# Reassignment of PSUM banks 5, 6 and 7 among the stages of the interleaved Fox attention, with new semaphore waits

A Trainium2 kernel in raw Bass, reviewed for correctness before it was run.

## The reference

~~~python
import math
import jax
import jax.numpy as jnp
from jax import lax
import numpy as np
D_MODEL = 2048
BATCH = 1
SEQ = 256
DEPTH = 2
CHUNK = 64
Q_BLOCK = 128
N_MIXERS = 2
RMS_EPS = 1e-6
NEG_INF = -1e30
MLA_HEADS = 16
MLA_Q_RANK = 512
MLA_KV_RANK = 512
MLA_NOPE = 128
MLA_ROPE = 64
MLA_V = 128
MLA_QK = MLA_NOPE + MLA_ROPE
MLA_IN = MLA_Q_RANK + MLA_KV_RANK + MLA_ROPE
ROPE_THETA = 10000.0
FOX_HEADS = 16
FOX_HEAD_DIM = D_MODEL // FOX_HEADS
FOX_IN = 4 * D_MODEL + FOX_HEADS
PEER_HEADS = 8
PEER_N_KEYS = 128
PEER_N_EXPERTS = PEER_N_KEYS * PEER_N_KEYS
PEER_D_KEY = 256
PEER_D_HALF = PEER_D_KEY // 2
PEER_TOPK = 16
PEER_TOKEN_BLOCK = 128
kernel_name = 'hybrid_mla_fox_peer_streaming_encoder'
def rms_norm(x, g):
    xf = x.astype(jnp.float32)
    y = xf * lax.rsqrt(jnp.mean(xf * xf, axis=-1, keepdims=True) + RMS_EPS)
    return (y * g.astype(jnp.float32)).astype(x.dtype)
def rotate(x, cos, sin):
    x1, x2 = jnp.split(x, 2, axis=-1)
    return jnp.concatenate([x1 * cos - x2 * sin, x2 * cos + x1 * sin], axis=-1)
def blocked_attention(q, k, v, scale, chunk_causal, log_decay=None):
    seq = q.shape[1]
    outs = []
    for qb in range(seq // Q_BLOCK):
        q0 = qb * Q_BLOCK
        q1 = q0 + Q_BLOCK
        logits = jnp.einsum('bqhd,bkhd->bhqk', q[:, q0:q1], k[:, :q1]).astype(jnp.float32) * scale
        t = jnp.arange(q0, q1)[:, None]
        s = jnp.arange(q1)[None, :]
        if chunk_causal:
            allowed = (s // CHUNK) <= (t // CHUNK)
        else:
            allowed = s <= t
        if log_decay is not None:
            logits = logits + (log_decay[:, :, q0:q1, None] - log_decay[:, :, None, :q1])
        logits = jnp.where(allowed, logits, NEG_INF)
        p = jax.nn.softmax(logits, axis=-1).astype(v.dtype)
        outs.append(jnp.einsum('bhqk,bkhd->bqhd', p, v[:, :q1]))
    return jnp.concatenate(outs, axis=1)
def mla_mixer(h, cos, sin, w_in, g_qa, w_qb, g_kva, w_kvb, g_q, g_k, w_o):
    b, s, _ = h.shape
    z = h @ w_in
    c_q, c_kv, k_rope = jnp.split(z, [MLA_Q_RANK, MLA_Q_RANK + MLA_KV_RANK], axis=-1)
    q = (rms_norm(c_q, g_qa) @ w_qb).reshape(b, s, MLA_HEADS, MLA_QK)
    kv = (rms_norm(c_kv, g_kva) @ w_kvb).reshape(b, s, MLA_HEADS, MLA_NOPE + MLA_V)
    k_nope, v = jnp.split(kv, [MLA_NOPE], axis=-1)
    k_rope = jnp.broadcast_to(k_rope[:, :, None, :], (b, s, MLA_HEADS, MLA_ROPE))
    k = jnp.concatenate([k_nope, k_rope], axis=-1)
    q = rms_norm(q, g_q)
    k = rms_norm(k, g_k)
    q = jnp.concatenate([q[..., :MLA_NOPE], rotate(q[..., MLA_NOPE:], cos, sin)], axis=-1)
    k = jnp.concatenate([k[..., :MLA_NOPE], rotate(k[..., MLA_NOPE:], cos, sin)], axis=-1)
    o = blocked_attention(q, k, v, 1.0 / math.sqrt(MLA_QK), chunk_causal=True)
    return o.reshape(b, s, MLA_HEADS * MLA_V) @ w_o
def fox_mixer(h, w_in, b_f, g_q, g_k, w_o):
    b, s, _ = h.shape
    z = h @ w_in
    q, k, v, gate, f_logit = jnp.split(z, [D_MODEL, 2 * D_MODEL, 3 * D_MODEL, 4 * D_MODEL], axis=-1)
    q = rms_norm(q.reshape(b, s, FOX_HEADS, FOX_HEAD_DIM), g_q)
    k = rms_norm(k.reshape(b, s, FOX_HEADS, FOX_HEAD_DIM), g_k)
    v = v.reshape(b, s, FOX_HEADS, FOX_HEAD_DIM)
    log_f = jax.nn.log_sigmoid((f_logit + b_f).astype(jnp.float32))
    c = jnp.cumsum(log_f, axis=1).transpose(0, 2, 1)
    o = blocked_attention(q, k, v, 1.0 / math.sqrt(FOX_HEAD_DIM), chunk_causal=False, log_decay=c)
    o = o.reshape(b, s, D_MODEL) * jax.nn.sigmoid(gate)
    return o @ w_o
def peer_ffn(h, w_q, sub_keys, u, v):
    b, s, d = h.shape
    t = b * s
    x = h.reshape(t, d)
    q = (x @ w_q).reshape(t, PEER_HEADS, 2, PEER_D_HALF)
    scores = jnp.einsum('thcd,cnd->thcn', q, sub_keys).astype(jnp.float32)
    top_s, top_i = lax.top_k(scores, PEER_TOPK)
    cand_s = top_s[..., 0, :, None] + top_s[..., 1, None, :]
    cand_i = top_i[..., 0, :, None] * PEER_N_KEYS + top_i[..., 1, None, :]
    cand_s = cand_s.reshape(t, PEER_HEADS, PEER_TOPK * PEER_TOPK)
    cand_i = cand_i.reshape(t, PEER_HEADS, PEER_TOPK * PEER_TOPK)
    best_s, pos = lax.top_k(cand_s, PEER_TOPK)
    idx = jnp.take_along_axis(cand_i, pos, axis=-1)
    g = jax.nn.softmax(best_s, axis=-1).astype(h.dtype)
    n_sel = PEER_HEADS * PEER_TOPK
    n_blk = t // PEER_TOKEN_BLOCK
    xb = x.reshape(n_blk, PEER_TOKEN_BLOCK, d)
    ib = idx.reshape(n_blk, PEER_TOKEN_BLOCK, n_sel)
    gb = g.reshape(n_blk, PEER_TOKEN_BLOCK, n_sel)
    def one_block(args):
        x_blk, i_blk, g_blk = args
        u_sel = u[i_blk]
        a = jax.nn.gelu(jnp.einsum('tkd,td->tk', u_sel, x_blk), approximate=False) * g_blk
        return jnp.einsum('tk,tkd->td', a, v[i_blk])
    out = lax.map(one_block, (xb, ib, gb))
    return out.reshape(b, s, d)
def setup_inputs(seed: int = 0) -> dict:
    key = jax.random.key(seed)
    ks = jax.random.split(key, 24)
    f32 = jnp.float32
    n_a = (DEPTH + N_MIXERS - 1) // N_MIXERS
    n_b = DEPTH // N_MIXERS
    def nrm(k, shape, scale):
        return jax.random.normal(k, shape, f32) * scale
    def gain(k, shape):
        return 1.0 + 0.02 * jax.random.normal(k, shape, f32)
    x = jax.random.normal(ks[0], (BATCH, SEQ, D_MODEL), f32)
    start = jax.random.randint(ks[1], (BATCH, 1), 0, 8 * SEQ, dtype=jnp.int32)
    positions = (start + jnp.arange(SEQ, dtype=jnp.int32)[None, :]).astype(jnp.int32)
    fox_b_f = jnp.linspace(1.0, 6.0, FOX_HEADS, dtype=f32)[None, :] + 0.1 * jax.random.normal(ks[15], (n_b, FOX_HEADS), f32)
    return {
        'x': x,
        'positions': positions,
        'norm_mix_g': gain(ks[2], (DEPTH, D_MODEL)),
        'norm_ffn_g': gain(ks[3], (DEPTH, D_MODEL)),
        'mla_w_in': nrm(ks[4], (n_a, D_MODEL, MLA_IN), D_MODEL ** -0.5),
        'mla_g_qa': gain(ks[5], (n_a, MLA_Q_RANK)),
        'mla_w_qb': nrm(ks[6], (n_a, MLA_Q_RANK, MLA_HEADS * MLA_QK), MLA_Q_RANK ** -0.5),
        'mla_g_kva': gain(ks[7], (n_a, MLA_KV_RANK)),
        'mla_w_kvb': nrm(ks[8], (n_a, MLA_KV_RANK, MLA_HEADS * (MLA_NOPE + MLA_V)), MLA_KV_RANK ** -0.5),
        'mla_g_q': gain(ks[9], (n_a, MLA_QK)),
        'mla_g_k': gain(ks[10], (n_a, MLA_QK)),
        'mla_w_o': nrm(ks[11], (n_a, MLA_HEADS * MLA_V, D_MODEL), (MLA_HEADS * MLA_V) ** -0.5),
        'fox_w_in': nrm(ks[12], (n_b, D_MODEL, FOX_IN), D_MODEL ** -0.5),
        'fox_b_f': fox_b_f,
        'fox_g_q': gain(ks[13], (n_b, FOX_HEAD_DIM)),
        'fox_g_k': gain(ks[14], (n_b, FOX_HEAD_DIM)),
        'fox_w_o': nrm(ks[16], (n_b, D_MODEL, D_MODEL), D_MODEL ** -0.5),
        'peer_w_q': nrm(ks[17], (DEPTH, D_MODEL, PEER_HEADS * PEER_D_KEY), D_MODEL ** -0.5),
        'peer_sub_keys': nrm(ks[18], (DEPTH, 2, PEER_N_KEYS, PEER_D_HALF), PEER_D_HALF ** -0.5),
        'peer_u': nrm(ks[19], (DEPTH, PEER_N_EXPERTS, D_MODEL), D_MODEL ** -0.5),
        'peer_v': nrm(ks[20], (DEPTH, PEER_N_EXPERTS, D_MODEL), PEER_HEADS ** -0.5),
    }
def reference(x, positions, norm_mix_g, norm_ffn_g, mla_w_in, mla_g_qa, mla_w_qb, mla_g_kva, mla_w_kvb, mla_g_q, mla_g_k, mla_w_o, fox_w_in, fox_b_f, fox_g_q, fox_g_k, fox_w_o, peer_w_q, peer_sub_keys, peer_u, peer_v):
    inv_freq = ROPE_THETA ** (-jnp.arange(0, MLA_ROPE, 2, dtype=jnp.float32) / MLA_ROPE)
    ang = positions.astype(jnp.float32)[..., None] * inv_freq
    cos = jnp.cos(ang)[:, :, None, :].astype(x.dtype)
    sin = jnp.sin(ang)[:, :, None, :].astype(x.dtype)
    for i in range(DEPTH):
        j = i // N_MIXERS
        h = rms_norm(x, norm_mix_g[i])
        if i % N_MIXERS == 0:
            y = mla_mixer(h, cos, sin, mla_w_in[j], mla_g_qa[j], mla_w_qb[j], mla_g_kva[j], mla_w_kvb[j], mla_g_q[j], mla_g_k[j], mla_w_o[j])
        else:
            y = fox_mixer(h, fox_w_in[j], fox_b_f[j], fox_g_q[j], fox_g_k[j], fox_w_o[j])
        x = x + y
        h = rms_norm(x, norm_ffn_g[i])
        x = x + peer_ffn(h, peer_w_q[i], peer_sub_keys[i], peer_u[i], peer_v[i])
    return x
_drawn_inputs = setup_inputs
def setup_inputs(seed=0):
    import zlib
    import numpy as np
    out = dict(_drawn_inputs(seed))
    spreads = {}
    factors = {'mla_g_qa': 2.809, 'mla_g_q': 2.806, 'mla_g_k': 2.916, 'fox_g_q': 5.53, 'fox_g_k': 5.787}
    for name, (base, spread) in spreads.items():
        noise = np.random.default_rng([zlib.crc32(name.encode()), seed]).standard_normal(out[name].shape)
        drawn = base * np.exp(spread * noise) if base else spread * noise
        out[name] = jnp.asarray(drawn.astype(out[name].dtype))
    for name, factor in factors.items():
        out[name] = (out[name] * factor).astype(out[name].dtype)
    return out
~~~

## The kernel before

This version failed with a data race:

~~~text
PsumBankConflict: PSUM bank conflict (core 0): PE WRITE(psum) and the earlier DVE READ(psum) both use PSUM bank 6, partitions 0-31, and nothing orders them: the earlier instruction is DVE instruction #1297 and engine PE is only synchronized with DVE instructions through #1295. Two engines may not access one 2048-byte PSUM bank within the same 32-partition quadrant at the same time, reads included and whether or not their bytes overlap (here partitions 0-127 on DVE and 0-127 on PE): the bank is one single-ported RAM per partition and the hardware does not arbitrate. On trn2 the NEFF runs to completion and NRT reports TRAINIUM_NC_ERROR_TYPE_PSUM_COLLISION (NRT_EXEC_COMPLETED_WITH_ERR, code 1004), a colliding read can return corrupted data and a colliding Activation or DVE write is mostly dropped; measured for every pairing of a PE write, an Activation read or write and a DVE read or write in one block, clean across quadrants and across banks. Order the two with a semaphore wait, or put them on different banks. (neuron-cc's scheduler fences such pairs, in a pass concourse does not run; Tile serializes the accesses to each PSUM bank.)
[cut]
~~~

Parts that the change does not touch are left out, as marked.

~~~python
from contextlib import ExitStack
import numpy as np
import concourse.bass as bass
from concourse import mybir
ALU = mybir.AluOpType
ACT = mybir.ActivationFunctionType
AX_X = mybir.AxisListType.X
F32 = mybir.dt.float32
I32 = mybir.dt.int32
U32 = mybir.dt.uint32
F32R = mybir.dt.float32r
P = 128
NB = 2
T = NB * P
D = 2048
KC = D // P
TILE = 512
CHUNK = 64
EPS = 1e-6
MASKED = -1e30
LOWEST = -3.0e38
Q_RANK = KV_RANK = 512
RC = Q_RANK // P
NOPE, ROPE, VDIM = 128, 64, 128
HALF = ROPE // 2
MLA_QK = NOPE + ROPE
HEADS = 16
HD = 128
PHEADS, KEYS, TOPK = 8, 128, 16
RING = 4
SLOTS = TOPK
TWO_PI = 6.283185307179586
ROUND_MAGIC = 12582912.0
PI_A, PI_B, PI_C = 6.28125, 1.93500518798828125e-3, 3.0199159819567e-7
PI_SAFE = 3.1415925
ROPE_THETA = 10000.0
MATCH_AT = 8
CHOOSE_AT = 10
COPY_Q_AT = 4
LEAD = 1
UNIT = SLOTS
WINDOW = PHEADS * SLOTS
UNITS = 2 * NB * PHEADS
PE_BANKS = 3
PE_COLS = PE_BANKS * TILE
STAGES = 4
MIX_AT = 1
IN_AT = 6
GROUP = 16
HEAD_AT = 14
OUT_AT = IN_AT + 4 * GROUP
LAST_OUT_AT = 83
FFN_AT = 91
PQ_AT = 96
OUT_ORDER = [(t, q) for t in range(3) for q in range(3)] + [(t, 3) for t in range(3)] + [(3, q) for q in range(4)]
# ... lines 56 to 82 left out
def hybrid_encoder(nc, x, positions, norm_mix_g, norm_ffn_g, mla_w_in, mla_g_qa, mla_w_qb, mla_g_kva,
                   mla_w_kvb, mla_g_q, mla_g_k, mla_w_o, fox_w_in, fox_b_f, fox_g_q, fox_g_k, fox_w_o,
                   peer_w_q, peer_sub_keys, peer_u, peer_v, inv_freq, out):
    with ExitStack() as ctx:
        def sb(name, shape, dt=F32):
            return ctx.enter_context(nc.sbuf_tensor(name, shape, dt))
# ... lines 89 to 93 left out
        def sem(name):
            return ctx.enter_context(nc.semaphore(name))
# ... lines 96 to 215 left out
        psum = ctx.enter_context(nc.psum_tensor("psum", [P, 8, TILE], F32))
# ... lines 217 to 305 left out
        W_MLA = 0
        W_PQ0 = W_MLA + 2 * 8
        S_IN = 0
        S_O0 = S_IN + 3
        G_IN = 0
        G_MLA = G_IN + 3
        G_O0 = G_MLA + 2 * 8
        mla = Attn(0, 2, 2, W_MLA, G_MLA)
        S_O, G_O = (S_O0,), (G_O0,)
# ... lines 315 to 317 left out
        M_MIX, M_IN, M_OUT, M_FFN, M_PQ = 0, 1, 65, 81, 82
        LOADS = 98
# ... lines 320 to 340 left out
        N_CONST = 9
        N_SMALL = 13
        block = ctx.enter_context(nc.Block())
        @block.sync
        def _(sp):
            def load_tile(half, number, parts):
                sp.wait_ge(w_used[half], number + 1)
                assert len(parts) == 4
                for dst, src in parts:
                    sp.dma_start(dst, src).then_inc(w_full[half], 16)
            def quarters(half, w, cols, n):
                step = w.shape[1] // 4
                return [(wbuf[:, half, q * step:(q + 1) * step, 0:n], w[:, q * step:(q + 1) * step, cols])
# ... lines 354 to 358 left out
            load_gains(0, norm_mix_g[0:1, :])
            def load_quarters(n, i, w, cols, width=TILE, free=False):
                for q in range(4):
                    if not free:
                        if q < 3:
                            sp.wait_ge(unit_used, 3 * (n + 2 * i - 1) + q + 1)
                        else:
                            half, number = psum_tile_before(n, i)
                            sp.wait_ge(g_full[half], 2 * number + 2)
                    sp.dma_start(values(q, width), w[:, 4 * q:4 * q + 4, cols]).then_inc(unit_full[q], 16)
            def all_used(n):
                half, number = psum_tile(n)
# ... lines 371 to 516 left out
        def _(pe):
# ... lines 518 to 588 left out
            def attention(at, g):
# ... lines 590 to 628 left out
                def out_transposes(j):
                    at.og_done.done(pe, g, j)
                    at.ot_done.done(pe, g, j, back=2)
                    if j + 2 < nj:
                        at.masked.done(pe, g, j + 2)
                    transpose(ot_bank(j % 2), og[:, j % 2, :]).then_inc(at.ot_full.sem, 1)
                def one(step):
                    for lag, stage in enumerate((logits, probs_transposes, values, out_transposes)):
# ... lines 637 to 661 left out
            def mla_groups():
                for e in (mla.t_full, mla.s_full, mla.pt_full, mla.o_full, mla.ot_full):
                    e.credit(pe)
                pe.wait_ge(lat_done, 4)
                run(mla_products(0))
                with pe.Fori(0, mla.groups - 1) as g:
                    for kind in range(2):
                        qk_transposes(mla, g, kind)
                    steps, pieces = attention(mla, g), mla_products(g + 1)
                    for i in range(max(len(steps), len(pieces))):
                        run(steps[i:i + 1])
                        run(pieces[i:i + 1])
# ... lines 674 to 738 left out
            def b_transposes(b, ffn, quads):
# ... lines 740 to 746 left out
                if ffn and quads[0] == 0:
                    pe.wait_ge(out_added, 4 * (b + 1))
                for q in quads:
                    for c in range(4):
                        k = 4 * q + c
                        last = transpose(psum[:, 3 + q, c * P:(c + 1) * P], normed[:, b, k * P:(k + 1) * P])
                    last.then_inc(bt_full, 1)
            def forget(b, q):
                if q == 0:
                    pe.wait_ge(bt_done, 8 * b + 4)
                    pe.wait_ge(forget_loaded, 16)
                for k in range(4 * q, 4 * q + 4):
                    last = pe.matmul(psum[:, 7, 0:HEADS], b_xT[:, k, :], w_forget[:, k, :],
                                     start=k == 0, stop=k == KC - 1)
                if q == 3:
                    last.then_inc(forget_full, 1)
            def decays(b):
                pe.wait_ge(forget_log, b + 1)
                if b:
                    pe.matmul(psum[0:HEADS, 7, 0:P], fl[:, 4, :], upto[:, P:T], start=True, stop=False)
                pe.matmul(psum[0:HEADS, 7, 0:P], fl[:, 4 + b, :], upto[:, 0:P], start=not b,
                          stop=True).then_inc(decay_full, 1)
            def gemm_quarter(job, m, q, bank, src):
                r, turn = stage_of(job, m)
                pe.wait_ge(stage_full[r], 16 * (turn + 1))
                for c in range(4):
                    k = 4 * q + c
                    last = pe.matmul(psum[:, bank, :], src[:, k, :], stage[:, r, c, :], start=k == 0, stop=k == KC - 1)
                last.then_inc(stage_used, 1)
            def in_quarter(b, i, q):
                if q == 0 and i < 2:
                    pe.wait_ge(bt_done, 8 * b + 4)
                elif q == 0:
                    pe.wait_ge(in_evac, 16 * b + i - 1)
                gemm_quarter(b, M_IN + 4 * i + q, q, 3 + i % 2, b_xT)
            def qk_turned(b, g, kind):
                number = 8 * b + 2 * g + kind
                pe.wait_ge(qk_normed, number + 1)
                if number % 8:
                    pe.wait_ge(qk_copied, number)
                else:
                    pe.wait_ge(bt_done, 8 * b + 4)
                src = (bq, bk)[kind]
                for c in range(4):
                    last = transpose(psum[:, 5, c * P:(c + 1) * P], src[:, c * P:(c + 1) * P])
                last.then_inc(qk_full, 1)
            def logits(b, h):
                number, j = HEADS * b + h, h % 4
                pe.wait_ge(qk_copied, 8 * b + 2 * (h // 4) + 2)
                pe.wait_ge(decay_ready, b + 1)
                if h:
                    pe.wait_ge(s_masked, number)
                else:
                    pe.wait_ge(bt_done, 8 * b + 4)
                for k in range(b + 1):
                    dst = psum[:, 6, k * P:(k + 1) * P]
                    keys = past_kT[:, h, :] if k == 0 else b_kT[:, j, :]
                    pe.matmul(dst, b_qT[:, j, :], keys, start=True, stop=False)
                    last = pe.matmul(dst, ident[0:HEADS, h:h + 1].broadcast_to([HEADS, P]),
                                     decayT[0:HEADS, k * P:(k + 1) * P], start=False, stop=True)
                last.then_inc(s_full, 1)
            def probs_turned(b, h):
                number = HEADS * b + h
                pe.wait_ge(s_exp, number + 1)
                if number:
                    pe.wait_ge(pt_done, number)
                for k in range(b + 1):
                    last = transpose(psum[:, 6, (2 + k) * P:(3 + k) * P], b_probs[:, k * P:(k + 1) * P])
                last.then_inc(pt_full, 1)
            def weighted(b, h):
                number, j = HEADS * b + h, h % 4
                pe.wait_ge(pt_done, number + 1)
                if number:
                    pe.wait_ge(og_done, number)
                pe.wait_ge(in_evac, 16 * b + 4 * (h // 4) + 3)
                for k in range(b + 1):
                    v = past_v[:, h * P:(h + 1) * P] if k == 0 else b_v[:, j * P:(j + 1) * P]
                    last = pe.matmul(psum[:, 7, 0:P], b_probsT[:, k, :], v, start=k == 0, stop=k == b)
                last.then_inc(o_full, 1)
            def out_turned(b, h):
                number = HEADS * b + h
                pe.wait_ge(og_done, number + 1)
                if number:
                    pe.wait_ge(ot_done, number)
                transpose(psum[:, 7, P:2 * P], b_og[:, :]).then_inc(ot_full, 1)
            def out_quarter(b, m):
                t, q = OUT_ORDER[m]
                if q == 0:
                    if t < 2:
                        pe.wait_ge(in_evac, 16 * b + 15 + t)
                    elif t == 2:
                        pe.wait_ge(qk_copied, 8 * b + 8)
                    else:
                        pe.wait_ge(out_added, 4 * b + 1)
                pe.wait_ge(ot_done, HEADS * b + 4 * q + 4)
                gemm_quarter(b, M_OUT + m, q, (3, 4, 5, 3)[t], b_attnT)
            def pq_quarter(b, i, q):
                if q == 0 and i < 2:
                    pe.wait_ge(bt_done, 8 * b + 8)
                elif q == 0:
                    pe.wait_ge(pq_evac, 4 * b + i - 1)
                gemm_quarter(b, M_PQ + 4 * i + q, q, 3 + i % 2, b_xT)
            def pq_turned(b, i):
                number = 4 * b + i
                pe.wait_ge(pq_evac, number + 1)
                if i:
                    pe.wait_ge(pqt_done, number)
                for c in range(4):
                    last = transpose(psum[:, 5, c * P:(c + 1) * P], bq[:, c * P:(c + 1) * P])
                last.then_inc(pqt_full, 1)
            def pq_scores(b, i):
                number = 4 * b + i
                pe.wait_ge(pqt_done, number + 1)
                if i:
                    pe.wait_ge(score_done, number)
                for c in range(4):
                    last = pe.matmul(psum[:, 6, c * KEYS:(c + 1) * KEYS], b_qT[:, c, :], keysT[:, 2 + c % 2, :],
                                     start=True, stop=True)
                last.then_inc(score_full, 1)
            def job(b, at):
                if MIX_AT + 2 <= at < MIX_AT + 4:
                    b_transposes(b, 0, range(2 * (at - MIX_AT - 2), 2 * (at - MIX_AT - 1)))
                if IN_AT <= at < IN_AT + 4:
                    forget(b, at - IN_AT)
                if at == IN_AT + 7:
                    decays(b)
                for h in range(HEADS):
                    lag = at - (IN_AT + GROUP * (h // 4) + HEAD_AT + 2 * (h % 4))
                    if lag == 0:
# ... lines 876 to 922 left out
        def _(act):
# ... lines 924 to 946 left out
            def copy_transposed(p, b):
                for q in range(4):
# ... lines 949 to 951 left out
                    nc.scalar.activation(dst, psum[:, bank, :].rearrange("p (k t) -> p k t", k=4),
                                         ACT.Copy).then_inc(ht_done, 1)
            def high_parts(n, width=TILE, qs=range(4)):
                for q in qs:
                    act.wait_ge(unit_full[q], 16 * (n + 1))
                    nc.scalar.activation(quarter(w_high, q, width), values(q, width), ACT.Copy).then_inc(unit_high, 1)
            def out_projection(at):
                at.ot_done.done(act, at.groups - 1, at.ot_done.n - 1)
                for c in range(4):
                    nc.scalar.activation(other[:, 4 * c:4 * c + 4, :], attnT[:, 4 * c:4 * c + 4, :],
                                         ACT.Copy).then_inc(attn_high, 1)
                for t in range(1, 4):
                    high_parts(S_O[at.layer] + t)
            def copy_out(gt, b, dst, n, func=ACT.Copy):
                gh, gn = gt
                act.wait_ge(g_full[gh], 2 * gn + b + 1)
                nc.scalar.activation(dst, gbank(gh, b)[:, 0:n], func).then_inc(evac[gh], 1)
            def latent():
# ... lines 970 to 980 left out
                for t in range(2):
                    for b in range(NB):
                        act.wait_ge(lat_full, 2 * t + b + 1)
                        nc.scalar.activation((cqT, ckvT)[t][:, :, b * P:(b + 1) * P],
                                             sbank(b)[:, 0:RC * P].rearrange("p (c t) -> p c t", c=RC),
                                             ACT.Copy).then_inc(lat_done, 1)
            def roots(at, g, kind):
                at.ss_ready.done(act, g, kind)
# ... lines 989 to 1006 left out
            def attention_steps(at, g, between=None):
# ... lines 1008 to 1016 left out
                def probs_copy(j):
# ... lines 1018 to 1020 left out
                    nc.scalar.activation(probsT[:, j % 2, 0:b + 1, :], pt_bank(j % 2)[:, 0:b + 1, :],
                                         ACT.Copy).then_inc(at.pt_done.sem, 1)
                def out_copy(j):
                    h, b = at.jobs[j]
                    at.ot_full.done(act, g, j)
                    act.sem_inc(held["act"], 1)
                    nc.scalar.activation(attnT[:, bass.ds(at.nh * g + h, 1), b * P:(b + 1) * P], ot_bank(j % 2).unsqueeze(1),
                                         ACT.Copy).then_inc(at.ot_done.sem, 1)
                def one(step):
                    if step < nj:
# ... lines 1031 to 1041 left out
            def mla_groups():
                for e in (mla.root_ready, mla.t_done, mla.exped, mla.pt_done, mla.ot_done):
                    e.credit(act)
                def copy_q(g):
# ... lines 1046 to 1066 left out
            def slot(n):
# ... lines 1068 to 1074 left out
                if s == 0:
                    act.wait_ge(gate_ready, number + 1)
                chain.step(nc.scalar.activation(acts[:, 1, r:r + 1], acts[:, 0, r:r + 1], ACT.Copy,
                                                scale=gates[:, number % 2, s:s + 1]))
                if n >= RING:
                    act.wait_ge(mm_done, n - RING + 1)
                chain.settle()
                nc.scalar.activation(diag[:, r, :], ident[:, :], ACT.Copy,
                                     scale=acts[:, 1, r:r + 1]).then_inc(diag_ready, 1)
            def soften(number):
# ... lines 1085 to 1087 left out
            def copy_first_queries(b):
                for c in range(2):
                    act.wait_ge(first_query, 2 * b + c + 1)
                    nc.scalar.activation(peer_qT[:, c, b * P:(b + 1) * P], psum[:, 4 + c, b * P:(b + 1) * P],
                                         ACT.Copy).then_inc(first_copied, 1)
            def first_head():
                copy_transposed(1, 0)
                copy_first_queries(0)
                copy_transposed(1, 1)
                act.wait_ge(first_match, 1)
                nc.scalar.activation(pick_flat, psum[:, 6, 0:2 * KEYS], ACT.Copy).then_inc(pick_ready, 1)
                copy_first_queries(1)
                act.wait_ge(first_copied, 4)
                act.sem_inc(query_done, 2)
                act.wait_ge(match_full, 1)
                nc.scalar.activation(scores[:, 0:2 * KEYS], psum[:, 7, 0:2 * KEYS], ACT.Copy).then_inc(match_done, 1)
                soften(0)
            def copy_queries(h, c):
                act.wait_ge(query_full, 2 * h + c + 1)
                act.wait_ge(match_full, h)
                nc.scalar.activation(peer_qT[:, c, :], psum[:, 4 + c, 0:T], ACT.Copy).then_inc(query_done, 1)
            def copy_matches(h):
                act.wait_ge(match_full, h + 1)
                act.wait_ge(pick_used, h)
                nc.scalar.activation(pick_flat, psum[:, 6, 0:2 * KEYS], ACT.Copy).then_inc(pick_ready, 1)
                nc.scalar.activation(scores[:, h * 2 * KEYS:(h + 1) * 2 * KEYS], psum[:, 7, 0:2 * KEYS],
                                     ACT.Copy).then_inc(match_done, 1)
            def b_square(b, ffn):
                if ffn:
                    act.wait_ge(out_added, 4 * (b + 1))
                else:
                    act.wait_ge(peer_added, b + 1)
# ... lines 1120 to 1123 left out
            def b_copies(b, ffn, quads):
                for q in quads:
                    act.wait_ge(bt_full, 8 * b + 4 * ffn + q + 1)
                    nc.scalar.activation(b_xT[:, 4 * q:4 * q + 4, :],
                                         psum[:, 3 + q, :].rearrange("p (k t) -> p k t", k=4),
                                         ACT.Copy).then_inc(bt_done, 1)
            def forget_logs(b):
                act.wait_ge(forget_in, b + 1)
                chain.step(nc.scalar.activation(fl[:, 3, :], fl[:, 1, :], ACT.Exp, scale=-1.0))
                chain.settle()
                nc.scalar.activation(fl[:, 3, :], fl[:, 3, :], ACT.Ln, bias=1.0).then_inc(forget_ln, 1)
            def in_copy(b, i):
                g, t = i // 4, i % 4
                act.wait_ge(stage_used, in_summed(b, i))
                src = psum[:, 3 + i % 2, :]
                if t < 2:
                    act.wait_ge(qk_ss, 8 * b + 2 * g + t)
                    act.wait_ge(qk_full, 8 * b + 2 * g + t - 1 if g else 8 * b)
                    if t == 0:
                        act.wait_ge(pqt_full, 4 * b)
                    nc.scalar.activation((bq, bk)[t], src, ACT.Copy).then_inc(in_evac, 1)
                elif t == 2:
                    act.wait_ge(o_full, HEADS * b + 4 * g)
                    dst = b_v if b else past_v[:, g * TILE:(g + 1) * TILE]
                    nc.scalar.activation(dst, src, ACT.Copy).then_inc(in_evac, 1)
                else:
                    act.wait_ge(og_done, HEADS * b + 4 * g)
                    nc.scalar.activation(b_gate, src, ACT.Sigmoid).then_inc(in_evac, 1)
            def qk_roots(b, g, kind):
                number = 8 * b + 2 * g + kind
                act.wait_ge(qk_ss, number + 1)
                c = 4 * kind
                square_root(h_root[:, c:c + 4], h_sum[:, c:c + 4], HD, qk_root)
            def qk_copy(b, g, kind):
                act.wait_ge(qk_full, 8 * b + 2 * g + kind + 1)
                act.wait_ge(s_full, HEADS * b + 4 * g)
                dst = b_qT if kind == 0 else b_kT if b else past_kT[:, 4 * g:4 * g + 4, :]
                nc.scalar.activation(dst, psum[:, 5, :].rearrange("p (h t) -> p h t", h=4), ACT.Copy,
                                     scale=g_cols[:, 2 + kind:3 + kind]).then_inc(qk_copied, 1)
            def exponential(b, h):
                number, c, n = HEADS * b + h, h % 8, (b + 1) * P
                act.wait_ge(s_neg, number + 1)
                act.wait_ge(pt_full, number)
                nc.scalar.activation(b_probs[:, 0:n], b_masked[:, 0:n], ACT.Exp, bias=neg_max[:, c:c + 1],
                                     accum_out=row_sum[:, c:c + 1]).then_inc(s_exp, 1)
            def probs_copy(b, h):
                number = HEADS * b + h
                act.wait_ge(pt_full, number + 1)
                act.wait_ge(o_full, number)
                nc.scalar.activation(b_probsT[:, 0:b + 1, :],
                                     psum[:, 6, 2 * P:(3 + b) * P].rearrange("p (k t) -> p k t", k=b + 1),
                                     ACT.Copy).then_inc(pt_done, 1)
            def out_copy(b, h):
                act.wait_ge(ot_full, HEADS * b + h + 1)
                nc.scalar.activation(b_attnT[:, h, :], psum[:, 7, P:2 * P], ACT.Copy).then_inc(ot_done, 1)
            def pq_copy(b, i):
                number = 4 * b + i
                act.wait_ge(stage_used, pq_summed(b, i))
                act.wait_ge(pqt_full, number)
                nc.scalar.activation(bq, psum[:, 3 + i % 2, :], ACT.Copy).then_inc(pq_evac, 1)
            def pq_turned(b, i):
                number = 4 * b + i
                act.wait_ge(pqt_full, number + 1)
                act.wait_ge(score_full, number)
                nc.scalar.activation(b_qT, psum[:, 5, :].rearrange("p (h t) -> p h t", h=4),
                                     ACT.Copy).then_inc(pqt_done, 1)
            def pq_scores(b, i):
                act.wait_ge(score_full, 4 * b + i + 1)
                dst = (scores_ahead, scores)[b]
                nc.scalar.activation(dst[:, i * TILE:(i + 1) * TILE], psum[:, 6, :], ACT.Copy).then_inc(score_done, 1)
            def job(b, at):
                if at == MIX_AT:
                    b_square(b, 0)
                if MIX_AT + 3 <= at < MIX_AT + 5:
                    b_copies(b, 0, range(2 * (at - MIX_AT - 3), 2 * (at - MIX_AT - 2)))
                if at == IN_AT + 5:
                    forget_logs(b)
                for h in range(HEADS):
                    lag = at - (IN_AT + GROUP * (h // 4) + HEAD_AT + 2 * (h % 4))
                    if lag == 2:
                        exponential(b, h)
                    if lag == 4:
                        probs_copy(b, h)
                    if lag == 8:
                        out_copy(b, h)
                for i in range(16):
                    if at == IN_AT + 4 * i + 4:
                        in_copy(b, i)
# ... lines 1212 to 1250 left out
            nc.scalar.activation(keysT[:, :, :], psum[:, 7, :].rearrange("p (m n) -> p m n", m=4),
                                 ACT.Copy).then_inc(keys_done, 1)
            act.wait_ge(angles_ready, 1)
            for m in range(2):
# ... lines 1255 to 1262 left out
        def _(dve):
            V = nc.vector
# ... lines 1265 to 1269 left out
            def angles():
# ... lines 1271 to 1276 left out
                chain.settle()
                step(V.tensor_scalar(ang[:, 1], ang[:, 0], 1.0 / TWO_PI, ROUND_MAGIC, ALU.mult, ALU.add))
                chain.settle()
                step(V.tensor_scalar(ang[:, 1], ang[:, 1], ROUND_MAGIC, None, ALU.subtract))
                for part in (PI_A, PI_B, PI_C):
                    chain.settle()
                    step(V.scalar_tensor_tensor(out=ang[:, 0], in0=ang[:, 1], scalar=-part, in1=ang[:, 0],
                                                op0=ALU.mult, op1=ALU.add))
                chain.settle()
                step(V.tensor_scalar(ang[:, 0], ang[:, 0], PI_SAFE, -PI_SAFE, ALU.min, ALU.max))
                chain.settle()
                step(V.scalar_tensor_tensor(out=ang[:, 1], in0=ang[:, 0], scalar=-1.0, in1=ang[:, 0],
                                            op0=ALU.mult, op1=ALU.max))
                chain.settle()
                V.tensor_scalar(ang[:, 1], ang[:, 1], -1.0, TWO_PI / 4, ALU.mult, ALU.add).then_inc(angles_ready, 1)
                step(V.tensor_scalar(g_cols[:, 0:1], g_cols[:, 0:1], MLA_QK ** -0.5, None, ALU.mult))
                step(V.tensor_scalar(g_cols[:, 2:3], g_cols[:, 2:3], HD ** -0.5, None, ALU.mult))
# ... lines 1294 to 1405 left out
            def attention(at, g, between=None):
                nj = len(at.jobs)
                mask = mask_fox if at.fox else mask_mla
                def mask_and_max(j):
# ... lines 1410 to 1414 left out
                    V.tensor_tensor_reduce(masked[:, j % 2, 0:n], sbank(j % 2)[:, 0:n], mask[:, T - n:T], 1.0,
                                           LOWEST, ALU.add, ALU.max, row_max[:, j:j + 1]).then_inc(at.masked.sem, 1)
                    at.masked.done(dve, g, j)
                    V.tensor_scalar(neg_max[:, j:j + 1], row_max[:, j:j + 1], -1.0, None,
# ... lines 1419 to 1461 left out
            def add_projection(at):
# ... lines 1463 to 1468 left out
                with dve.Fori(0, 2) as i:
                    for t in range(2):
                        gh, gn = (g0 + t) % 2, (g0 + t) // 2 + i
                        for b in range(NB):
                            dve.wait_ge(g_full[gh], 2 * gn + b + 1)
                            cols = resid[:, b, bass.ds(i * 2 * TILE + t * TILE, TILE)]
                            V.tensor_tensor(cols, gbank(gh, b), cols, ALU.add).then_inc(evac[gh], 1)
                for t in range(2):
                    dve.wait_ge(evac[(g0 + t) % 2], 2 * ((g0 + t) // 2 + 1) + 4)
                dve.sem_inc(o_added, 1)
            def choose(number, part):
# ... lines 1480 to 1505 left out
                if part == 1:
                    for c in range(2):
                        step(V.max_index(top_i[:, c, 8:16], top_s[:, c, 8:16], pick2[:, c, :]))
                    step(V.tensor_tensor(cand[:, :].rearrange("p (i j) -> p i j", i=TOPK),
                                         top_s[:, 0, :].unsqueeze(2).broadcast_to([P, TOPK, TOPK]),
                                         top_s[:, 1, :].unsqueeze(1).broadcast_to([P, TOPK, TOPK]), ALU.add))
                    chain.settle()
                    step(V.tensor_scalar(top_if[:, 0, :], top_i[:, 0, :], float(KEYS), None, ALU.mult))
                    step(V.tensor_scalar(top_if[:, 1, :], top_i[:, 1, :], float(layer * KEYS * KEYS), None, ALU.add))
                    step(V.max(best[:, 0:8], cand[:, :]))
                    chain.settle()
                    step(V.max_index(best_pos[:, 0:8], best[:, 0:8], cand[:, :]))
                    step(V.match_replace(cand2[:, :], best[:, 0:8], cand[:, :], LOWEST))
                    chain.settle()
                    step(V.max(best[:, 8:16], cand2[:, :]))
                    chain.settle()
                    V.tensor_scalar(soft[:, 0:1], best[:, 0:1], -1.0, None, ALU.mult).then_inc(best_ready, 1)
                if part == 2:
# ... lines 1524 to 1536 left out
                    chain.settle()
                    step(V.tensor_reduce(key_f[:, :], onehot[:, :, :], AX_X, ALU.add))
                    chain.settle()
                    if number > 1:
                        dve.wait_ge(mm_done, (number - 1) * SLOTS)
                    V.tensor_tensor(index[:, p, :], key_f[:, 0:TOPK], key_f[:, TOPK:2 * TOPK],
                                    ALU.add).then_inc(index_ready, 1)
                    dve.wait_ge(exp_ready, number + 1)
                    step(V.reciprocal(soft[:, 2:3], soft[:, 1:2]))
                    chain.settle()
                    V.tensor_scalar(gates[:, p, :], soft_e[:, :], soft[:, 2:3], None, ALU.mult).then_inc(gate_ready, 1)
            def dot(n):
# ... lines 1549 to 1552 left out
                V.tensor_tensor_reduce(u_ring[:, r, :], u_ring[:, r, :], normed[:, b, :], 1.0, 0.0,
                                       ALU.mult, ALU.add, dots[:, r:r + 1]).then_inc(dot_done, 1)
            def axpy(n):
                r, b = n % RING, n // WINDOW % NB
# ... lines 1557 to 1560 left out
                V.scalar_tensor_tensor(out=resid[:, b, PE_COLS:D], in0=v_ring[:, r, PE_COLS:D],
                                       scalar=acts[:, 1, r:r + 1], in1=resid[:, b, PE_COLS:D],
                                       op0=ALU.mult, op1=ALU.add).then_inc(axpy_done, 1)
            def close(window):
                b = window % NB
                dve.wait_ge(mm_done, (window + 1) * WINDOW)
                dve.wait_ge(axpy_done, (window + 1) * WINDOW)
                V.tensor_tensor(resid[:, b, 0:PE_COLS], psum[:, 0:PE_BANKS, :].rearrange("p q n -> p (q n)"),
                                resid[:, b, 0:PE_COLS], ALU.add).then_inc(peer_added, 1)
            def b_norm(b, ffn):
                dve.wait_ge(bn_root, 2 * b + ffn + 1)
# ... lines 1572 to 1581 left out
            def forget_sums(b):
                dve.wait_ge(forget_full, b + 1)
                step(V.tensor_tensor(fl[:, 0, :], psum[:, 7, 0:HEADS], b_f[:, :], ALU.add))
                chain.settle()
                step(V.tensor_scalar(fl[:, 2, :], fl[:, 0, :], 0.0, None, ALU.min))
                V.scalar_tensor_tensor(out=fl[:, 1, :], in0=fl[:, 0, :], scalar=-1.0, in1=fl[:, 0, :],
                                       op0=ALU.mult, op1=ALU.max).then_inc(forget_in, 1)
            def forget_logs(b):
                dve.wait_ge(forget_ln, b + 1)
# ... lines 1591 to 1593 left out
                dve.wait_ge(decay_full, b + 1)
                V.tensor_scalar(decayT[0:HEADS, b * P:(b + 1) * P], psum[0:HEADS, 7, 0:P], -1.0, None,
                                ALU.mult).then_inc(decay_ready, 1)
            def qk_squares(b, g, kind):
                dve.wait_ge(in_evac, 16 * b + 4 * g + kind + 1)
                dve.wait_ge(qk_full, 8 * b + 2 * g + kind)
                src, junk = ((bq, bk), (bk, bq))[kind]
                for h in range(4):
                    c, cols = 4 * kind + h, slice(h * P, (h + 1) * P)
                    last = sum_squares(src[:, cols], junk[:, cols], h_sum[:, c:c + 1])
                last.then_inc(qk_ss, 1)
            def qk_norm(b, g, kind):
                dve.wait_ge(qk_root, 8 * b + 2 * g + kind + 1)
                c, src = 4 * kind, (bq, bk)[kind].rearrange("p (h d) -> p h d", h=4)
                step(V.reciprocal(h_inv[:, c:c + 4], h_root[:, c:c + 4]))
                chain.settle()
                V.tensor_tensor(src, src, h_inv[:, c:c + 4].unsqueeze(2).broadcast_to([P, 4, P]),
                                ALU.mult).then_inc(qk_normed, 1)
            def mask_and_max(b, h):
                number, c, n = HEADS * b + h, h % 8, (b + 1) * P
                dve.wait_ge(s_full, number + 1)
                dve.wait_ge(s_exp, number)
                V.tensor_tensor_reduce(b_masked[:, 0:n], psum[:, 6, 0:n], mask_fox[:, T - n:T], 1.0,
                                       LOWEST, ALU.add, ALU.max, row_max[:, c:c + 1]).then_inc(s_masked, 1)
                dve.wait_ge(s_masked, number + 1)
                V.tensor_scalar(neg_max[:, c:c + 1], row_max[:, c:c + 1], -1.0, None, ALU.mult).then_inc(s_neg, 1)
            def gated(b, h):
                number, c, j = HEADS * b + h, h % 8, h % 4
                dve.wait_ge(o_full, number + 1)
                dve.wait_ge(in_evac, 16 * b + 4 * (h // 4) + 4)
                dve.wait_ge(ot_full, number)
                step(V.reciprocal(inv_sum[:, c:c + 1], row_sum[:, c:c + 1]))
                chain.settle()
                V.scalar_tensor_tensor(out=b_og, in0=psum[:, 7, 0:P], scalar=inv_sum[:, c:c + 1],
                                       in1=b_gate[:, j * P:(j + 1) * P],
                                       op0=ALU.mult, op1=ALU.mult).then_inc(og_done, 1)
            def out_add(b, t):
                dve.wait_ge(stage_used, out_summed(b, t))
                cols = resid[:, b, t * TILE:(t + 1) * TILE]
                V.tensor_tensor(cols, psum[:, (3, 4, 5, 3)[t], :], cols, ALU.add).then_inc(out_added, 1)
            def job(b, at):
                if at == MIX_AT + 1:
                    b_norm(b, 0)
                if at == IN_AT + 4:
                    forget_sums(b)
                if at == IN_AT + 6:
                    forget_logs(b)
                if at == IN_AT + 8:
                    decays(b)
                for h in range(HEADS):
                    lag = at - (IN_AT + GROUP * (h // 4) + HEAD_AT + 2 * (h % 4))
                    if lag == 1:
                        mask_and_max(b, h)
                    if lag == 6:
                        gated(b, h)
                for g in range(4):
                    for kind in range(2):
                        lag = at - (IN_AT + GROUP * g + 4 * kind)
                        if lag == 5:
                            qk_squares(b, g, kind)
                        if lag == 7:
                            qk_norm(b, g, kind)
                for t in range(3):
                    if at == LAST_OUT_AT + t + 1:
                        out_add(b, t)
                if at == LAST_OUT_AT + 7:
                    out_add(b, 3)
                if at == FFN_AT + 1:
                    b_norm(b, 1)
            def peer():
                for part in range(3):
                    choose(0, part)
                for n in range(UNITS * SLOTS):
# ... lines 1667 to 1686 left out
_INS = ["x", "positions", "norm_mix_g", "norm_ffn_g", "mla_w_in", "mla_g_qa", "mla_w_qb", "mla_g_kva",
        "mla_w_kvb", "mla_g_q", "mla_g_k", "mla_w_o", "fox_w_in", "fox_b_f", "fox_g_q", "fox_g_k",
        "fox_w_o", "peer_w_q", "peer_sub_keys", "peer_u", "peer_v"]
def kernel(**inputs):
# ... lines 1691 to 1694 left out
    def add(name, a):
        arrays[f"in_{name}_dram"] = a
        args.append(nc.dram_tensor(f"in_{name}_dram", a.shape, mybir.dt.from_np(a.dtype), kind="ExternalInput").ap())
    for name in _INS:
        add(name, np.ascontiguousarray(inputs[name]))
    exponents = np.arange(0, ROPE, 2, dtype=np.float32) / np.float32(ROPE)
    add("inv_freq", np.power(np.float32(ROPE_THETA), -exponents, dtype=np.float32)[None, :])
    out = nc.dram_tensor("out_0_dram", (1, T, D), F32, kind="ExternalOutput").ap()
    hybrid_encoder(nc, *args, out)
# ... lines 1704 to 1706 left out
~~~

## The change

The change separates the Fox attention stages so that each shared PSUM bank passes cleanly between TensorE and its readers. Query/key transposes and logits now share bank 6, weighted values have bank 5, and the probability and output transposes share bank 7. The third output-projection tile moves to bank 6. The waits on `s_masked`, `qk_copied`, `pt_done`, `ot_done` and `ot_full` are rewritten so that a bank is written only after its earlier readers finish, while the software pipeline over heads keeps its schedule.

~~~diff
--- before.py
+++ after.py
@@ -781,24 +781,20 @@
                 gemm_quarter(b, M_IN + 4 * i + q, q, 3 + i % 2, b_xT)
             def qk_turned(b, g, kind):
                 number = 8 * b + 2 * g + kind
                 pe.wait_ge(qk_normed, number + 1)
-                if number % 8:
-                    pe.wait_ge(qk_copied, number)
-                else:
-                    pe.wait_ge(bt_done, 8 * b + 4)
+                pe.wait_ge(qk_copied, number)
+                pe.wait_ge(bt_done, 8 * b + 4)
+                pe.wait_ge(s_masked, HEADS * b + 4 * g)
                 src = (bq, bk)[kind]
                 for c in range(4):
-                    last = transpose(psum[:, 5, c * P:(c + 1) * P], src[:, c * P:(c + 1) * P])
+                    last = transpose(psum[:, 6, c * P:(c + 1) * P], src[:, c * P:(c + 1) * P])
                 last.then_inc(qk_full, 1)
             def logits(b, h):
                 number, j = HEADS * b + h, h % 4
                 pe.wait_ge(qk_copied, 8 * b + 2 * (h // 4) + 2)
                 pe.wait_ge(decay_ready, b + 1)
-                if h:
-                    pe.wait_ge(s_masked, number)
-                else:
-                    pe.wait_ge(bt_done, 8 * b + 4)
+                pe.wait_ge(s_masked, number)
                 for k in range(b + 1):
                     dst = psum[:, 6, k * P:(k + 1) * P]
                     keys = past_kT[:, h, :] if k == 0 else b_kT[:, j, :]
                     pe.matmul(dst, b_qT[:, j, :], keys, start=True, stop=False)
@@ -807,12 +803,12 @@
                 last.then_inc(s_full, 1)
             def probs_turned(b, h):
                 number = HEADS * b + h
                 pe.wait_ge(s_exp, number + 1)
-                if number:
-                    pe.wait_ge(pt_done, number)
+                pe.wait_ge(pt_done, number)
+                pe.wait_ge(ot_done, max(HEADS * b + h // 4 * 4, number - 2))
                 for k in range(b + 1):
-                    last = transpose(psum[:, 6, (2 + k) * P:(3 + k) * P], b_probs[:, k * P:(k + 1) * P])
+                    last = transpose(psum[:, 7, k * P:(k + 1) * P], b_probs[:, k * P:(k + 1) * P])
                 last.then_inc(pt_full, 1)
             def weighted(b, h):
                 number, j = HEADS * b + h, h % 4
                 pe.wait_ge(pt_done, number + 1)
@@ -820,27 +816,27 @@
                     pe.wait_ge(og_done, number)
                 pe.wait_ge(in_evac, 16 * b + 4 * (h // 4) + 3)
                 for k in range(b + 1):
                     v = past_v[:, h * P:(h + 1) * P] if k == 0 else b_v[:, j * P:(j + 1) * P]
-                    last = pe.matmul(psum[:, 7, 0:P], b_probsT[:, k, :], v, start=k == 0, stop=k == b)
+                    last = pe.matmul(psum[:, 5, 0:P], b_probsT[:, k, :], v, start=k == 0, stop=k == b)
                 last.then_inc(o_full, 1)
             def out_turned(b, h):
                 number = HEADS * b + h
                 pe.wait_ge(og_done, number + 1)
-                if number:
-                    pe.wait_ge(ot_done, number)
-                transpose(psum[:, 7, P:2 * P], b_og[:, :]).then_inc(ot_full, 1)
+                pe.wait_ge(ot_done, number)
+                pe.wait_ge(pt_done, number + (2 if h % 4 < 3 else 1))
+                transpose(psum[:, 7, T:T + P], b_og[:, :]).then_inc(ot_full, 1)
             def out_quarter(b, m):
                 t, q = OUT_ORDER[m]
                 if q == 0:
                     if t < 2:
                         pe.wait_ge(in_evac, 16 * b + 15 + t)
                     elif t == 2:
-                        pe.wait_ge(qk_copied, 8 * b + 8)
+                        pe.wait_ge(s_masked, HEADS * (b + 1))
                     else:
                         pe.wait_ge(out_added, 4 * b + 1)
                 pe.wait_ge(ot_done, HEADS * b + 4 * q + 4)
-                gemm_quarter(b, M_OUT + m, q, (3, 4, 5, 3)[t], b_attnT)
+                gemm_quarter(b, M_OUT + m, q, (3, 4, 6, 3)[t], b_attnT)
             def pq_quarter(b, i, q):
                 if q == 0 and i < 2:
                     pe.wait_ge(bt_done, 8 * b + 8)
                 elif q == 0:
@@ -1157,9 +1153,9 @@
             def qk_copy(b, g, kind):
                 act.wait_ge(qk_full, 8 * b + 2 * g + kind + 1)
                 act.wait_ge(s_full, HEADS * b + 4 * g)
                 dst = b_qT if kind == 0 else b_kT if b else past_kT[:, 4 * g:4 * g + 4, :]
-                nc.scalar.activation(dst, psum[:, 5, :].rearrange("p (h t) -> p h t", h=4), ACT.Copy,
+                nc.scalar.activation(dst, psum[:, 6, :].rearrange("p (h t) -> p h t", h=4), ACT.Copy,
                                      scale=g_cols[:, 2 + kind:3 + kind]).then_inc(qk_copied, 1)
             def exponential(b, h):
                 number, c, n = HEADS * b + h, h % 8, (b + 1) * P
                 act.wait_ge(s_neg, number + 1)
@@ -1169,14 +1165,16 @@
             def probs_copy(b, h):
                 number = HEADS * b + h
                 act.wait_ge(pt_full, number + 1)
                 act.wait_ge(o_full, number)
+                if h % 4 > 1:
+                    act.wait_ge(ot_full, number - 1)
                 nc.scalar.activation(b_probsT[:, 0:b + 1, :],
-                                     psum[:, 6, 2 * P:(3 + b) * P].rearrange("p (k t) -> p k t", k=b + 1),
+                                     psum[:, 7, 0:(1 + b) * P].rearrange("p (k t) -> p k t", k=b + 1),
                                      ACT.Copy).then_inc(pt_done, 1)
             def out_copy(b, h):
                 act.wait_ge(ot_full, HEADS * b + h + 1)
-                nc.scalar.activation(b_attnT[:, h, :], psum[:, 7, P:2 * P], ACT.Copy).then_inc(ot_done, 1)
+                nc.scalar.activation(b_attnT[:, h, :], psum[:, 7, T:T + P], ACT.Copy).then_inc(ot_done, 1)
             def pq_copy(b, i):
                 number = 4 * b + i
                 act.wait_ge(stage_used, pq_summed(b, i))
                 act.wait_ge(pqt_full, number)
@@ -1623,15 +1621,15 @@
                 dve.wait_ge(in_evac, 16 * b + 4 * (h // 4) + 4)
                 dve.wait_ge(ot_full, number)
                 step(V.reciprocal(inv_sum[:, c:c + 1], row_sum[:, c:c + 1]))
                 chain.settle()
-                V.scalar_tensor_tensor(out=b_og, in0=psum[:, 7, 0:P], scalar=inv_sum[:, c:c + 1],
+                V.scalar_tensor_tensor(out=b_og, in0=psum[:, 5, 0:P], scalar=inv_sum[:, c:c + 1],
                                        in1=b_gate[:, j * P:(j + 1) * P],
                                        op0=ALU.mult, op1=ALU.mult).then_inc(og_done, 1)
             def out_add(b, t):
                 dve.wait_ge(stage_used, out_summed(b, t))
                 cols = resid[:, b, t * TILE:(t + 1) * TILE]
-                V.tensor_tensor(cols, psum[:, (3, 4, 5, 3)[t], :], cols, ALU.add).then_inc(out_added, 1)
+                V.tensor_tensor(cols, psum[:, (3, 4, 6, 3)[t], :], cols, ALU.add).then_inc(out_added, 1)
             def job(b, at):
                 if at == MIX_AT + 1:
                     b_norm(b, 0)
                 if at == IN_AT + 4:
~~~

## The check

The check is the build for the chip, then a run in the instruction-level simulator with its race detector on. The run must end, and the outputs must be finite and agree with the reference within bounds. The ways it can end:

A. it passes
B. a data race: two accesses to the same memory (SBUF, PSUM or DRAM) that nothing orders, a PSUM bank conflict among them
C. a semaphore race: a wait that different increments can meet, or an increment or clear that is not ordered with a wait and can change what the wait sees
D. deadlock or hang: instructions wait on each other for ever, whether the build finds the cycle, the simulator stops, or the run times out
E. NaN or inf turns up in an output or on the way
F. wrong values: finite, but they differ from the reference by more than the check allows
G. a read of memory that was never written or still holds another tile's data, or an access out of bounds
H. the build refuses the kernel: no space, an operand or instruction that the hardware rules do not allow, or a check of the builder such as low-precision accumulation
I. the chip stops the program with an error

## The review, before the run

The rule that matters is the Trainium skill's "PSUM — Partial Sum Buffer": two engines may not use one bank and quadrant at once, even on disjoint columns. Each bank is therefore traced as a unit.

**Bank 6: safe.**
- `qk_turned` waits for `s_masked >= HEADS*b + 4*g`, so the VectorE reads of earlier heads are over. It also waits for `qk_copied >= number` and `bt_done`.
- `logits` waits for both copies of its group and for `s_masked >= number`. `mask_and_max` waits for `s_full`.
- The old failure, probability transposes beside the mask's read, is gone.
- `out_quarter` at t=2 waits for `s_masked >= HEADS*(b+1)`. No other write enters bank 6 before `out_add(b, 2)`, so its accumulation over q survives.

**Bank 5: safe.** `weighted` waits for `og_done >= number`, and `gated` waits for `o_full`. The earlier `b_copies` read is covered by `bt_done`. The later FFN transposes wait for `out_added`.

**Bank 7 at entry: safe.** The forget sums and decays finish before `logits` passes `decay_ready`. The first probability transpose follows through `s_exp`.

**SBUF reuse: safe.** `b_probs` is guarded by `pt_full`, `b_probsT` by `o_full`, and `b_og` by `ot_full`.

**Deadlock: none found.** `out_turned(h)` needs the next head's `probs_copy`, which is one step earlier on ScalarE. `probs_turned(4g)` needs the previous group's last `out_copy`, which is about five steps earlier. `wait_ge(..., 0)` is already used elsewhere.

**Bank 7 inside a group: the doubtful place.** ScalarE's visible lags are 2, 4 and 8, and VectorE's are 1 and 6. That leaves 0, 3, 5 and 7 for TensorE's logits, probability transpose, weighted product and output transpose. These TensorE calls are partly hidden, so the lags after 0 are inferred.

Heads are two steps apart. At 21 steps after a group's start, head 0 has lag 7, head 1 lag 5 and head 2 lag 3. The loop is `for h in range(HEADS)`, so TensorE issues `out_turned(0)`, `weighted(1)`, `probs_turned(2)` in that order.

For b=0, g=0 the waits are:
- `out_turned(0)` waits for `pt_done >= 2`, writes columns 256–383, and raises `ot_full` to 1.
- `weighted(1)` waits for `pt_done >= 2`, `og_done >= 1` and `in_evac`, all independent of `out_copy(0)`.
- `probs_turned(2)` waits for `s_exp >= 3`, `pt_done >= 2` and `ot_done >= max(0, 0) = 0`, then writes bank 7.
- `out_copy(0)` on ScalarE waits only for `ot_full >= 1`, then reads bank 7.

No wait places `out_copy(0)` before `probs_turned(2)` or after it. `s_exp >= 3` comes from `exponential(2)`, two steps before `out_copy(0)` in ScalarE's program, so it proves nothing about that copy. Head 3 repeats the fault: `probs_turned(3)` requires `ot_done >= 1`, while `out_copy(1)` reads after `ot_full >= 2`.

The waits suit the opposite order, probability transpose first and output transpose second. Then `ot_full` would cover both writes, `ot_done >= number - 2` would protect the next pair, and `act.wait_ge(ot_full, number - 1)` in `probs_copy` would be needed. ScalarE's visible loop also runs heads upward, so `out_copy(h-2)` precedes `probs_copy(h)` and that wait is already met. This suggests that the order of the `if` lines was taken for the order of issue.

In ascending order, `probs_turned` needs `ot_done >= number - 1` for the third and fourth heads. Alternatively, `out_copy` must wait for the later probability transpose.

Columns, shapes and dtypes agree: two 128-column probability blocks end at column 256, and `T:T + P` begins there. A collision report would come before any comparison of values.

The place that deserves the least trust is the `ot_done` threshold in `probs_turned`, against `out_copy`.

Chances: A 0.15, B 0.78, C 0.01, D 0.02, E 0.005, F 0.02, G 0.005, H 0.005, I 0.005.

Forecast: B.

## The result

The version failed with a data race.

~~~text
PsumBankConflict: PSUM bank conflict (core 0): Activation READ(psum) and the earlier PE WRITE(psum) both use PSUM bank 7, partitions 0-31, and nothing orders them: the earlier instruction is PE instruction #2099 and engine Activation is only synchronized with PE instructions through #2097. Two engines may not access one 2048-byte PSUM bank within the same 32-partition quadrant at the same time, reads included and whether or not their bytes overlap (here partitions 0-127 on PE and 0-127 on Activation): the bank is one single-ported RAM per partition and the hardware does not arbitrate. On trn2 the NEFF runs to completion and NRT reports TRAINIUM_NC_ERROR_TYPE_PSUM_COLLISION (NRT_EXEC_COMPLETED_WITH_ERR, code 1004), a colliding read can return corrupted data and a colliding Activation or DVE write is mostly dropped; measured for every pairing of a PE write, an Activation read or write and a DVE read or write in one block, clean across quadrants and across banks. Order the two with a semaphore wait, or put them on different banks. (neuron-cc's scheduler fences such pairs, in a pass concourse does not run; Tile serializes the accesses to each PSUM bank.)
Prior Instruction I-7834 :  PE Matmult wait:S[ot_done]>=0 out=[dt.float32@psum_set+3584:[[4096, 128], [1, 128]]] in=[dt.float32@ident_set:[[128, 128], [1, 128]], dt.float32@wbuf_set+15616:[[16384, 128], [1, 128]]] start_tensor_calc=True stop_tensor_calc=True is_transpose=True tile_size=(128, 128) tile_position=(0, 0)  update:S[pt_full]++1
Current Instruction I-13167 : ACT Activation wait:S[ot_full]>=1 out=[dt.float32@normedT_set+2048:[[4096, 128], [1, 128]]] in=[dt.float32@psum_set+3840:[[4096, 128], [1, 128]], 0, 1, 0] func=ActivationFunctionType.Copy  update:S[ot_done]++1
~~~

## The repair

A later version passed the same check. Against the failing version:

~~~diff
--- before.py
+++ after.py
@@ -860,19 +860,19 @@
                                      start=True, stop=True)
                 last.then_inc(score_full, 1)
             def job(b, at):
                 if MIX_AT + 2 <= at < MIX_AT + 4:
                     b_transposes(b, 0, range(2 * (at - MIX_AT - 2), 2 * (at - MIX_AT - 1)))
                 if IN_AT <= at < IN_AT + 4:
                     forget(b, at - IN_AT)
                 if at == IN_AT + 7:
                     decays(b)
-                for h in range(HEADS):
+                for h in reversed(range(HEADS)):
                     lag = at - (IN_AT + GROUP * (h // 4) + HEAD_AT + 2 * (h % 4))
                     if lag == 0:
                         logits(b, h)
                     if lag == 3:
                         probs_turned(b, h)
                     if lag == 5:
                         weighted(b, h)
                     if lag == 7:
                         out_turned(b, h)
~~~

## Why

**The fault.** At the failing version TensorE walks its heads upward: `for h in reversed(range(HEADS))` in the repair was `for h in range(HEADS)`. The repair's context shows the lags: 0 for `logits`, 3 for `probs_turned`, 5 for `weighted`, 7 for `out_turned`. Heads of a group are two steps apart. So at the step where head h has lag 7, head h+1 has lag 5 and head h+2 has lag 3. Ascending issue is `out_turned(h)`, `weighted(h+1)`, `probs_turned(h+2)`.

After the change both transposes are in bank 7, the probability transpose at columns 0 onward and the output transpose at `T:T + P`. `out_turned(h)` raises `ot_full`, which releases `out_copy(h)` on ScalarE to read bank 7. `probs_turned(h+2)` then writes bank 7 again. Its guard is `pe.wait_ge(ot_done, max(HEADS * b + h // 4 * 4, number - 2))`. For head h+2 of the same group this asks for HEADS*b + h copies, and `out_copy(b, h)` is copy number HEADS*b + h + 1. Nothing orders the pair.

**Matching the message.** The PE write goes to element 3584 = 7 × 512, bank 7 column 0, and updates `pt_full`. That is `probs_turned`. The read is at 3840 = 7 × 512 + 256, after `ot_full >= 1`. That is `out_copy(0, 0)`.

The write's printed wait is `ot_done >= 0`. At b=0 the threshold is 0 for heads 0, 1 and 2, 1 for head 3 and at least 4 after that. At b=1 it is at least 16. Heads 0 and 1 are excluded because `out_turned(0, 0)` waits for `pt_done >= 2`, so their transposes come before it, and ScalarE is ordered after them through `ot_full`. The write is therefore `probs_turned(0, 2)`.

Its other waits, `s_exp >= 3` and `pt_done >= 2`, are met by ScalarE instructions that precede `out_copy(0, 0)`.

**The repair.** One line changes: the loop runs downward. The same step now issues `probs_turned(h+2)`, `weighted(h+1)`, `out_turned(h)`. The waits are unchanged, and they now fit (counts for b=0; at b=1 each is 16 higher):
- `ot_full >= h+1` comes after the probability transpose of head h+2 in TensorE's program order, so both later reads, `out_copy(h)` and `probs_copy(h+2)`, are behind both writes.
- The next write, `probs_turned(h+3)`, waits for `pt_done >= h+3` and `ot_done >= h+1`, so both reads are over.
- `out_turned(2)` and `out_turned(3)`, which have no later probability transpose in their group, wait for `pt_done >= 4` in group 0, the last `probs_copy` of that group.
- The first `probs_turned` of the next group waits for all copies of the previous group.

Logits fall on steps of the other parity, and one group's last lag-7 step (13 steps after its first head) precedes the next group's start (16), so among these stages reversing changes only the order within those shared steps. This is a real cure: the order of events on TensorE changes, and the conflicting pair is ordered by semaphores.

**What the evidence does not settle.** The failing run's message names one conflict. Head 3 has the same gap in the code (`ot_done >= 1` against `out_copy(1)`), but no run reported it. A stricter threshold of `ot_done >= number - 1` with ascending order was not run.

## On a chip

Yes, it would do harm if the two accesses overlapped: the "PSUM" page of the Trainium skill says that a TensorE write and a ScalarE read in one bank and quadrant raise a collision even on disjoint columns, that the run ends with status 1004, and that the read may get wrong data. Whether they overlap depends on timing, since no wait in the code orders the two.

## The review in hindsight

The review chose the right letter and the right pair. The deciding step was to line up the lags at one step and read the loop direction: "TensorE issues `out_turned(0)`, `weighted(1)`, `probs_turned(2)` in that order". It then compared `ot_done >= max(0, 0) = 0` with the read of `out_copy(0)`, which is exactly the reported pair. The lags 3, 5 and 7 were an inference, marked as such, and the repair's context confirms them. It also saw that "The waits suit the opposite order", which is the repair.

One real flaw is small: it said that in the opposite order `act.wait_ge(ot_full, number - 1)` in `probs_copy` "would be needed", and then that the same wait is already met. ScalarE's loop is untouched by the repair and still puts `out_copy(h-2)`, with the same threshold, before `probs_copy(h)`, so the wait stays redundant; only the ordering it names is needed.

## What to carry to other kernels

When two pipelined stages are moved into one PSUM bank, list the order in which a single engine issues the stages of different heads within one step; that order comes from the loop direction as much as from the lags. Then check each reader against every write issued after the one that releases it, because a semaphore raised by one write says nothing about the next. Disjoint columns do not help: the Trainium skill's "PSUM" page makes the unit the bank and quadrant.
